# A change to a kernel

A Trainium2 kernel in raw Bass. Each change is traced through the code before it is run; then its result is given, and at the end why.

## The inputs

From the reference program:

~~~python
D_MODEL = 1024
BATCH = 1
SEQ = 256
DEPTH = 2
N_META = 16
N_HEADS = 16
N_KV_HEADS = 4
HEAD_DIM = 64
GQA_GROUP = N_HEADS // N_KV_HEADS
WINDOW = 128
BLOCK = 128
FRONT_PAD = (-N_META) % BLOCK
POOL_WINDOWS = (2, 4, 8, 16)
N_POOL_GROUPS = len(POOL_WINDOWS)
POOL_GROUP_DIM = D_MODEL // 8
POOL_DIM = N_POOL_GROUPS * POOL_GROUP_DIM
Q_DIM = N_HEADS * HEAD_DIM
KV_DIM = N_KV_HEADS * HEAD_DIM
IN_COLS = POOL_DIM + Q_DIM + 2 * KV_DIM + 2 * D_MODEL
SPLITS = [POOL_DIM, POOL_DIM + Q_DIM, POOL_DIM + Q_DIM + KV_DIM,
          POOL_DIM + Q_DIM + 2 * KV_DIM, POOL_DIM + Q_DIM + 2 * KV_DIM + D_MODEL]
D_FF = ((8 * D_MODEL // 3 + 127) // 128) * 128
RMS_EPS = 1e-6
NEG_INF = -1e30
FFN1_PRE, FFN1_POST, MIX_PRE, MIX_POST, FFN2_PRE, FFN2_POST = range(6)
kernel_name = "hybrid_pool_swa_gated_macaron"
_drawn_inputs = setup_inputs
def setup_inputs(seed: int = 0) -> dict:
    key = jax.random.key(seed)
    ks = jax.random.split(key, 13)
    nrm = lambda k, shape, fan_in: jax.random.normal(k, shape, jnp.float32) * (fan_in ** -0.5)
    x = jax.random.normal(ks[0], (BATCH, SEQ, D_MODEL), jnp.float32)
    meta_tokens = jax.random.normal(ks[1], (N_META, D_MODEL), jnp.float32)
    norm_g = 1.0 + 0.05 * jax.random.normal(ks[2], (DEPTH, 6, D_MODEL), jnp.float32)
    ffn_w_in = nrm(ks[3], (DEPTH, 2, D_MODEL, 2 * D_FF), D_MODEL)
    ffn_w_out = nrm(ks[4], (DEPTH, 2, D_FF, D_MODEL), D_FF)
    w_in = nrm(ks[5], (DEPTH, D_MODEL, IN_COLS), D_MODEL)
    pool_w_grp = nrm(ks[6], (DEPTH, N_POOL_GROUPS, POOL_GROUP_DIM, POOL_GROUP_DIM), POOL_GROUP_DIM)
    pool_scale = 1.0 + 0.05 * jax.random.normal(ks[7], (DEPTH, POOL_DIM), jnp.float32)
    w_pool_proj = nrm(ks[8], (DEPTH, POOL_DIM, D_MODEL), POOL_DIM)
    sinks = 0.5 * jax.random.normal(ks[9], (DEPTH, N_HEADS), jnp.float32)
    w_attn_proj = nrm(ks[10], (DEPTH, Q_DIM, D_MODEL), Q_DIM)
    w_o = nrm(ks[11], (DEPTH, D_MODEL, D_MODEL), D_MODEL)
    return {"x": x, "meta_tokens": meta_tokens, "norm_g": norm_g,
            "ffn_w_in": ffn_w_in, "ffn_w_out": ffn_w_out, "w_in": w_in,
            "pool_w_grp": pool_w_grp, "pool_scale": pool_scale,
            "w_pool_proj": w_pool_proj, "sinks": sinks,
            "w_attn_proj": w_attn_proj, "w_o": w_o}
def setup_inputs(seed=0):
    import zlib
    import numpy as np
    out = dict(_drawn_inputs(seed))
    spreads = {}
    factors = {'sinks': 5.523}
    for name, (base, spread) in spreads.items():
        noise = np.random.default_rng([zlib.crc32(name.encode()), seed]).standard_normal(out[name].shape)
        drawn = base * np.exp(spread * noise) if base else spread * noise
        out[name] = __import__('jax').numpy.asarray(drawn.astype(out[name].dtype))
    for name, factor in factors.items():
        out[name] = (out[name] * factor).astype(out[name].dtype)
    return out
~~~

## The kernel

This version passes the check below. Parts that the changes do not touch are left out, as marked.

~~~python
from contextlib import ExitStack
import numpy as np
import concourse.bass as bass
from concourse import mybir
F32 = mybir.dt.float32
F32R = mybir.dt.float32r
ALU = mybir.AluOpType
ACT = mybir.ActivationFunctionType
AX_X = mybir.AxisListType.X
ds = bass.ds
P = 128
D = 1024
SEQ = 256
META = 16
T = META + SEQ
# ... lines 16 to 31 left out
B1, B2 = slice(META, META + P), slice(META + P, T)
# ... lines 33 to 43 left out
PAD = POOL_WINDOWS[-1]
# ... lines 45 to 49 left out
assert N_IN == 22 and sum(OUT_K) == KF and UNITS % RING == 0
# ... lines 51 to 53 left out
F_FFN_IN, F_FFN_OUT = (0, 54), (22, 76)
F_KV, F_Q, F_POOL, F_GATE, F_PP, F_AP, F_WO = 26, 28, 32, 34, 42, 46, 50
FINISHERS = 80
FFN_LAG = 8
TR0 = FFN_LAG - 4
NORMS = 6
# ... lines 60 to 65 stand in the diff
    return n // NORMS * sum(ADDS) + sum(ADDS[:n % NORMS])
def slopes():
    return [2.0 ** (-8.0 * (h + 1) / HEADS) for h in range(HEADS)]
def head_at(i):
    tile, side = divmod(i, 2)
    group, t = divmod(tile, 4)
# ... lines 72 to 75 left out
def unit_k(u):
    for first in U_FFN_OUT:
        if first <= u < first + N_OUT:
            return OUT_K[(u - first) % 4]
# ... lines 80 to 88 left out
def trunk(nc, x, meta_tokens, norm_g, ffn_w_in, ffn_w_out, w_in, pool_w_grp, pool_scale, w_pool_proj,
          sinks, w_attn_proj, w_o, geometry, out):
    with ExitStack() as ctx:
        def sb(name, shape, dt=F32):
            return ctx.enter_context(nc.sbuf_tensor(name, shape, dt))
        def sem(name):
            return ctx.enter_context(nc.semaphore(name))
        raw = sb("raw", [P, RING, KD * UW])
        w_hi = sb("w_hi", [P, RING, KD * UW], F32R)
        w_lo = sb("w_lo", [P, RING, KD * UW], F32R)
        h = sb("h", [P, KD, T])
        x_hi = sb("x_hi", [P, KD, T], F32R)
        x_lo = sb("x_lo", [P, KD, T], F32R)
        y = sb("y", [P, KD, T])
        sq = sb("sq", [P, 2, T])
        acc = sb("acc", [P, T])
        r = sb("r", [P, T])
        tmp = sb("tmp", [P, 2, PAD + T])
        var = sb("var", [P, 4])
        rt = sb("rt", [P, 4])
        half = sb("half", [P, 4])
        root = sb("root", [P, 4])
        first_sums = sb("first_sums", [P, 4])
        near = sb("near", [P, 4])
        gain0 = sb("gain0", [P, 1])
        halved = sb("halved", [P, 4])
        eps = sb("eps", [P, 1])
        sums = sb("sums", [P, 4])
        ssq = sb("ssq", [P, 2])
        ident = sb("ident", [P, P])
        ones = sb("ones", [P, 1])
        g_all = sb("g_all", [P, DEPTH * NORMS * KD + DEPTH * GROUPS])
        g_cur = sb("g_cur", [P, NORMS * KD])
        half_g = sb("half_g", [P, KD])
        g_next = sb("g_next", [P, KD])
        scale_cur = sb("scale_cur", [P, GROUPS])
        sink_all = sb("sink_all", [P, DEPTH * HEADS])
        sink_cur = sb("sink_cur", [P, HEADS])
        minus_sink = sb("minus_sink", [P, HEADS])
        geo = sb("geo", [P, BAND + META + GROUPS * PAD + KD])
# ... lines 129 to 134 left out
        ffn_items = [("hid_hi", [P, KF, T], F32R), ("hid_lo", [P, KF, T], F32R), ("gate_r", [P, 2, T], F32),
                     ("silu", [P, 2, T], F32), ("up_r", [P, 2, T], F32), ("hid_f", [P, 2, T], F32)]
        mix_items = [("kT", [P, 2, T], F32), ("v_tok", [P, 2, KV_DIM], F32), ("v_meta", [META, KV_DIM], F32),
# ... lines 138 to 140 left out
                     ("z_lo", [P, GROUPS, T], F32R), ("o_hi", [P, KD, T], F32R), ("o_lo", [P, KD, T], F32R),
# ... lines 142 to 145 left out
        arena = sb("arena", [P, arena_bytes // 4])
# ... lines 147 to 153 left out
        hid_hi, hid_lo, gate_r, silu, up_r, hid_f = place(ffn_items)
        (kT, v_tok, v_meta, v_pair, gates, pool_u, z_hi, z_lo, o_hi, o_lo, s_buf, pT, pT_meta, s0, stats0,
         stats, w_grp) = place(mix_items)
        h0_scaled = r
        win = tmp
        vT_pair = tmp[:, :, 0:P]
# ... lines 160 to 165 left out
        n_rows = DEPTH * NORMS * KD + DEPTH * GROUPS
# ... lines 167 to 170 left out
        bank = [ctx.enter_context(nc.psum_tensor(f"bank{b}", [P, 512], F32)) for b in range(8)]
        score_bank = (bank[2], bank[3])
        pT_bank, pTm_bank, o_bank, small = bank[4], bank[5], bank[6], bank[7]
        warm = o_bank
        S_SUM, S_BC = 0, 128
# ... lines 176 to 197 left out
        t_ready = sem("t_ready")
        xhi_ready = sem("xhi_ready")
# ... lines 200 to 202 left out
        acc_done = sem("acc_done")
        ssq_done = sem("ssq_done")
        var_ready = sem("var_ready")
        root_done = sem("root_done")
        newton = sem("newton")
        rt_ready = sem("rt_ready")
# ... lines 209 to 214 stand in the diff
        hid_ready = sem("hid_ready")
        v_spread = sem("v_spread")
        v_turned = sem("v_turned")
        v_ready = sem("v_ready")
        s0_done = sem("s0_done")
        s0_step = sem("s0_step")
# ... lines 221 to 265 left out
        def _(sp):
            sp.dma_start(first_rows[0:DEPTH * NORMS * KD, :], norm_g.rearrange("l n (k p) -> (l n k) p", p=P)
# ... lines 268 to 281 left out
            def ffn_loads(l, f):
# ... lines 283 to 296 left out
                if token_major(l, f):
# ... lines 298 to 304 left out
                    load(u0 + N_END, norm_g[l, NORMS - 1:NORMS, :].to_broadcast([P, D]), raw[:, (u0 + N_END) % RING, 0:D])
# ... lines 306 to 347 left out
            for b in range(2):
                for n in range(2):
                    c = slice(n * HALF_D, (n + 1) * HALF_D)
# ... lines 351 to 354 left out
        def _(pe):
            pe.sem_inc(unit_done, RING)
            pe.sem_inc(ssq_done, 2)
            def weights(u, k, mt):
                s = u % RING
                return [w[:, s, k * UW + mt * P:k * UW + (mt + 1) * P] for w in (w_hi, w_lo)]
# ... lines 361 to 368 left out
            def deep_pair(u, l, a_hi, a_lo, operand_ready, t, t0=0):
                unit_split(u, l)
                unit_split(u + 1, l)
                for k in range(KD):
                    operand_ready(k)
                    for c in range(4):
                        if k == 0:
                            tile_free(t + c, l, 4)
                        last = products(bank[c], weights(u + c // 2, k, c % 2), a_hi[:, k, :], a_lo[:, k, :],
                                        k == 0, k == KD - 1, t0)
                        if k == KD - 1:
                            last.then_inc(first_done if c % 2 == 0 else unit_done, 1)
# ... lines 381 to 394 stand in the diff
                            sum_part(q, l, 0)
                        if (k, c) == SPREAD_AT:
                            spread_rms(q, l)
                        w = weights(u + c // 2, k, c % 2)
                        t0 = starts[c // 2]
                        if k < HIGH_FIRST:
                            pe.matmul(bank[banks[c]][:, t0:T], w[0], x_lo[:, k, t0:T], start=False, stop=False)
                            continue
                        last = products(bank[banks[c]], w, x_hi[:, k, :], x_lo[:, k, :], False, k == KD - 1, t0)
                        if k == KD - 1:
                            last.then_inc(first_done if c % 2 == 0 else unit_done, 1)
            def first_pair():
                for c in range(2):
                    for k in range(KD):
# ... lines 409 to 419 left out
                        for mt in range(2):
                            last = products(bank[2 * c + mt], weights(c, k, mt), x_hi[:, k, :], x_lo[:, k, :],
# ... lines 422 to 424 left out
            def unit_tile(u, l, mt, b, nk, a_hi, a_lo, t0=0):
                for k in range(nk):
                    last = products(bank[b], weights(u, k, mt), a_hi[:, k, :], a_lo[:, k, :], k == 0, k == nk - 1, t0)
                last.then_inc(first_done if mt == 0 else unit_done, 1)
            def unit(u, l, t, banks, lag, nk, a_hi, a_lo, more=0, more_t=0, t0=0, between=None, fresh=False):
                unit_split(u, l, more)
                for mt in range(2):
# ... lines 432 to 435 left out
                    unit_tile(u, l, mt, banks[mt], nk, a_hi, a_lo, t0)
            def sum_part(q, l, part):
                n = l * NORMS + q
# ... lines 439 to 442 left out
                elif part == SUM_PARTS[q] - 1:
# ... lines 444 to 447 left out
                for b, (first, size) in enumerate(blocks(q, l)):
                    if 0 < part == SUM_PARTS[q] - 1 and b == 1:
                        pe.wait_ge(sq_done, (n + 1) * KD)
                    last = pe.matmul(small[:, S_SUM + b:S_SUM + b + 1], src[:, first:first + size], ones[:, 0:1],
                                     start=(part == 0 and b == 0), stop=(part == SUM_PARTS[q] - 1),
                                     skip_group_check=True)
                if part == SUM_PARTS[q] - 1:
                    last.then_inc(ssq_done, 1)
            def keep_dense(n, by):
                for _ in range(n):
                    pe.matmul(warm[:, 0:SEQ], by[:, 0, META:META + P], by[:, 1, META:T], start=True, stop=True)
            def spread_rms(q, l):
                pe.wait_ge(rt_ready, l * NORMS + q + 1)
# ... lines 461 to 466 stand in the diff
            def x_high_tile(n, l):
                pe.wait_ge(xhi_ready, l * 4 * KD + n + 1)
            def ffn(f, l, t0=0):
                u0, tile0 = U_FFN_IN[f], T_FFN_IN[f]
                in_turn = (((4, 5), FFN_LAG), ((2, 3), 4), ((0, 1), FFN_LAG), ((2, 3), 4))
                if l + f == 0:
                    first_pair()
                else:
                    deep_three(u0, l, 4 * f, (0, 3 * KD)[f], (t0, t0, t0), FFN_BANKS)
                for j, (banks, lag) in enumerate(in_turn):
                    if j == 0 and l + f > 0:
                        continue
                    unit(u0 + 2 + j, l, tile0 + 4 + 2 * j, banks, lag, KD, x_hi, x_lo, t0=t0,
                         between=(lambda: spread_rms(4 * f, l)) if j == 0 else None, fresh=j == 1 and l + f > 0)
                with pe.Fori(0, (N_IN - 6) // 4) as i:
                    for j, (banks, lag) in enumerate(in_turn):
                        unit(u0 + 6 + j, l, tile0 + 12 + 2 * j, banks, lag, KD, x_hi, x_lo, i * 4, i * 8, t0)
# ... lines 484 to 486 left out
                for u in range(N_OUT):
# ... lines 488 to 490 left out
                    for mt in range(2):
# ... lines 492 to 495 left out
                        for k in range(OUT_K[j]):
                            kk = OUT_K0[j] + k
                            last = products(bank[2 * pair + mt], weights(u0 + u, k, mt), hid_hi[:, kk, :],
                                            hid_lo[:, kk, :], kk == 0, kk == KF - 1, t0)
                        if mt == 0 and j == 3:
                            last.then_inc(first_done, 1)
                    last.then_inc(unit_done, 1)
                sum_part(4 * f + 1, l, 1)
                sum_part(4 * f + 1, l, 2)
                keep_dense(WARM_RMS, hid_hi)
                spread_rms(4 * f + 1, l)
                keep_dense(WARM_X, hid_hi)
            def turn_h(i):
                if i == 0:
                    pe.wait_ge(h_ready, DEPTH * 3 * KD)
                if i >= 2:
                    pe.wait_ge(h_tok_ready, i - 1)
                b, half_d = divmod(i, 2)
                for j in range(4):
                    last = pe.transpose(bank[6 + i % 2][:, j * P:(j + 1) * P], h[:, 4 * half_d + j, (B1, B2)[b]], ident[:, :])
                last.then_inc(h_turned, 1)
            def end_out(l):
                u0 = U_FFN_OUT[1]
                for n in range(2):
                    banks = END_BANKS[n]
                    for g, (k0, nk) in enumerate(zip(END_K0, END_K)):
# ... lines 522 to 529 left out
                        def tile(k, b):
                            cols = slice(META + b * P, META + (b + 1) * P)
                            w = [t[:, s, (k - k0) * HALF_D:(k - k0 + 1) * HALF_D] for t in (w_hi, w_lo)]
                            ps = bank[banks[b]]
                            pe.matmul(ps[:, :], hid_hi[:, k, cols], w[0], start=k == 0, stop=False)
                            pe.matmul(ps[:, :], hid_hi[:, k, cols], w[1], start=False, stop=False)
                            return pe.matmul(ps[:, :], hid_lo[:, k, cols], w[0], start=False, stop=k == KF - 1)
# ... lines 537 to 548 left out
            def turn_v(l):
                for j in range(2):
                    for b, blk in enumerate((B1, B2)):
                        pe.transpose(pT_bank[:, b * KV_DIM + j * P:b * KV_DIM + (j + 1) * P], vT[:, j, blk], ident[:, :])
                for j in range(2):
                    pe.transpose(pTm_bank[:, j * P:(j + 1) * P], vT[:, j, 0:P], ident[:, :])
                pe.wait_ge(v_spread, l + 1)
                for j in range(2):
                    last = pe.transpose(pTm_bank[:, KV_DIM + j * P:KV_DIM + (j + 1) * P], vT_pair[:, j, :], ident[:, :])
                last.then_inc(v_turned, 1)
            def rows(i):
                return slice((i % 2) * DH, (i % 2) * DH + DH)
            def scores0(l):
                for i in range(HEADS):
                    last = pe.matmul((o_bank, small)[i % 2][0:META, i // 2 * META:(i // 2 + 1) * META], qT[rows(i), i // 2, 0:META],
# ... lines 564 to 574 left out
            def turn_p(i, l):
# ... lines 576 to 579 left out
                pe.transpose(pT_bank[:, 0:P], s[:, T + META:BAND], ident[:, :])
                pe.transpose(pT_bank[:, P:2 * P], s[:, META:META + P], ident[:, :])
                last = pe.transpose(pT_bank[:, 2 * P:3 * P], s[:, META + P:T], ident[:, :])
                if i % 2 == 1:
                    c = i // 2 % 2 * P
                    last = pe.transpose(pTm_bank[:, 0:P], p_meta[:, c:c + P], ident[:, :])
                last.then_inc(pT_done, 1)
            def attend_meta(l):
# ... lines 588 to 590 left out
                for i in range(HEADS):
                    c = slice(kv_at(i) * DH, (kv_at(i) + 1) * DH)
                    last = pe.matmul(small[rows(i), i // 2 * META:(i // 2 + 1) * META], v_meta[0:META, c],
                                     p0T[0:META, i, 0:META], start=True, stop=True)
                last.then_inc(o_meta_done, 1)
            def attend(n, l):
# ... lines 597 to 602 left out
                v_cols = [slice(kv_at(i) * DH, (kv_at(i) + 1) * DH) for i in pair]
                for i in pair:
                    pe.matmul(o_bank[rows(i), META:T], v_tok[:, 0, v_cols[i % 2]], pT[:, i % 2, 0:2 * P], start=True,
                              stop=False, skip_group_check=True)
                for i in pair:
                    pe.matmul(o_bank[rows(i), META + P:T], v_tok[:, 1, v_cols[i % 2]], pT[:, i % 2, 2 * P:3 * P],
                              start=False, stop=False, skip_group_check=True)
                pe.matmul(o_bank[:, META:T], v_pair[:, n // 4, :], pT_meta[:, n % 2, :], start=False, stop=True,
                          skip_group_check=True).then_inc(o_done, 1)
            def group(g, l):
# ... lines 613 to 618 left out
                pe.matmul(small[:, S_BC:S_BC + T], w_grp[:, g, :], pool_u[:, g, PAD:], start=True, stop=True
                          ).then_inc(grp_done, 1)
            def after_kv(l, t0):
                for n in range(1, 4):
                    unit(U_Q + n, l, T_Q + 2 * n, Q_BANKS[n], (8, 6, 4, 4)[n], KD, x_hi, x_lo, t0=t0, fresh=n == 1)
                    if n == 2:
                        turn_v(l)
                unit(U_POOL, l, T_POOL, (2, 3), 2, KD, x_hi, x_lo)
                if meta_queries(l):
                    scores0(l)
                unit(U_POOL + 1, l, T_POOL + 2, (0, 1), 4, KD, x_hi, x_lo)
                def gate_tile(m):
# ... lines 631 to 633 left out
                    unit_tile(U_GATE + m // 2, l, m % 2, m % 2, KD, x_hi, x_lo, t0)
# ... lines 635 to 664 left out
                for m in range(4):
                    b = 2 * (m % 2)
                    unit(U_AP + m, l, T_AP + 2 * m, (b, b + 1), 4, KD, o_hi, o_lo, t0=t0)
                deep_pair(U_WO, l, x_hi, x_lo, lambda k: x_tile(2 * KD + k, l), t=T_WO, t0=t0)
                unit(U_WO + 2, l, T_WO + 4, (0, 1), 4, KD, x_hi, x_lo, t0=t0)
                unit_split(U_WO + 3, l)
                tile_free(T_WO + 6, l, 4)
                unit_tile(U_WO + 3, l, 0, 2, KD, x_hi, x_lo, t0)
                tile_free(T_WO + 7, l, 4)
                unit_tile(U_WO + 3, l, 1, 3, KD, x_hi, x_lo, t0)
                sum_part(3, l, 0)
                sum_part(3, l, 1)
                keep_dense(WARM_RMS, o_hi)
                spread_rms(3, l)
                keep_dense(WARM_X, o_hi)
                ffn(1, l, t0)
            pe.wait_ge(consts, 1)
            for _ in range(WARM_FIRST):
                pe.matmul(warm[:, :], ident[:, :], ident[:, :].unsqueeze(1).to_broadcast([P, 4, P]), start=True, stop=True)
            for _ in range(WARM_SHORT):
                pe.matmul(warm[:, 0:2 * P], ident[:, :], ident[:, :].unsqueeze(1).to_broadcast([P, 2, P]), start=True, stop=True)
            pe.wait_ge(inputs_in, 16 * 2)
            for k in range(KD):
                if k == 2:
                    pe.wait_ge(rows_in, 16 * 2)
                    pe.transpose(small[:, 0:n_rows], first_rows, ident[0:n_rows, 0:n_rows]).then_inc(first_T, 1)
# ... lines 691 to 694 left out
                b = bank[k]
                pe.transpose(b[:, 0:META], first_meta[:, k * P:(k + 1) * P], ident[0:META, 0:META])
                pe.transpose(b[:, B1], first_x[:, 0, k * P:(k + 1) * P], ident[:, :])
                pe.transpose(b[:, B2], first_x[:, 1, k * P:(k + 1) * P], ident[:, :]).then_inc(first_T, 1)
            for l in range(DEPTH):
                ffn(0, l)
                deep_three(U_K, l, 2, KD, (0, 0, 0 if l < DEPTH - 1 else META), KVQ_BANKS)
# ... lines 702 to 707 left out
        def _(act):
# ... lines 709 to 715 left out
                last.then_inc(hi_done, 1)
            def square(n, m, src, ready, at):
                act.wait_ge(ready, at)
                if m < 2:
                    act.wait_ge(ssq_done, n + 1)
                else:
# ... lines 722 to 728 stand in the diff
                act.activation(sq[:, 1, cut:T], last_bank[:, cut:T], ACT.Square).then_inc(sq_done, 1)
            def take_root(n):
                act.wait_ge(ssq_done, n + 2)
                act.activation(root[:, 0:3], small[:, S_SUM:S_SUM + 3], ACT.Sqrt, scale=1.0 / D, bias=eps[:, 0:1]
                               ).then_inc(root_done, 1)
            def x_high(columns, h_before, k):
                act.wait_ge(h_ready, h_before + k + 1)
                act.activation(x_hi[:, k, :], h[:, k, :], ACT.Copy, scale=columns[:, k:k + 1]).then_inc(xhi_ready, 1)
            def scale_h0(columns, by):
                act.activation(h0_scaled[:, :], h[:, 0, :], ACT.Copy, scale=columns[:, 0:1])
                act.activation(gain0[:, :], columns[:, 0:1], ACT.Copy, scale=by).then_inc(early_ready, 1)
# ... lines 740 to 751 left out
            def ffn(f, l):
# ... lines 753 to 769 left out
                def out_squares(i):
                    for m in range(2 * i, min(2 * i + 2, KD - 1)):
                        square(l * NORMS + 4 * f + 1, m, y[:, m, :], tile_read,
                               l * TILES + T_FFN_OUT[f] + m + 1 + TR0)
                    if i == 3:
                        scale_h0(g_cur[:, 2 * KD:3 * KD] if f == 0 else g_next, 0.5)
                        last_square(l * NORMS + 4 * f + 1, bank[3], l * UNITS + u0 + N_OUT + RING)
                        take_root(l * NORMS + 4 * f + 1)
# ... lines 778 to 793 left out
            def take_h(i):
                act.wait_ge(h_turned, i + 1)
                b, half_d = divmod(i, 2)
                act.activation(h_tok[:, b, half_d * HALF_D:(half_d + 1) * HALF_D], bank[6 + i % 2][:, :], ACT.Copy
                               ).then_inc(h_tok_ready, 1)
            def square_tok(n, b):
# ... lines 800 to 805 left out
                act.activation(sq_tok, bank[END_BANKS[n][b]][:, :], ACT.Square,
# ... lines 807 to 832 left out
            def take_pT(i, l):
# ... lines 834 to 837 left out
                if i % 2 == 1:
                    if i == 1:
                        act.wait_ge(consts, l + 2)
                    for b in range(2):
                        rows, cols = slice(2 * META * b, 2 * META * (b + 1)), slice(P * b, P * (b + 1))
                        last = act.activation(pT_meta[rows, i // 2 % 2, cols], pTm_bank[rows, 0:P], ACT.Copy)
# ... lines 844 to 847 left out
            def merge_hi(m, l):
                act.wait_ge(merged, l * KD + m + 1)
                act.activation(x_hi[:, m, :], gates[:, m, :], ACT.Copy, scale=0.5).then_inc(xhi_ready, 1)
            act.dma_start(first_meta, meta_tokens).then_inc(inputs_in, 16)
            act.dma_start(first_rows[DEPTH * NORMS * KD:n_rows, :], pool_scale.rearrange("l (g p) -> (l g) p", p=P)
                          ).then_inc(rows_in, 16)
            act.preload_act_table(ACT.Silu)
            def first_h(k):
                act.wait_ge(first_T, k + 1 if k < 2 else k + 2)
                act.activation(h[:, k, :], bank[k][:, 0:T], ACT.Copy).then_inc(first_odd, 1)
            def first_operand(k):
                if k % 2 == 0:
                    act.wait_ge(h_ready, k + 2)
                else:
                    act.wait_ge(first_odd, k // 2 + 1)
                act.activation(x_hi[:, k, :], h[:, k, :], ACT.Copy, scale=g_next[:, k:k + 1]).then_inc(xhi_ready, 1)
# ... lines 864 to 873 left out
            for piece in range(4):
                k = 2 * piece
                first_operand(k)
# ... lines 877 to 886 left out
            act.dma_start(sink_all[:, :], sinks.rearrange("(o l) h -> o (l h)", o=1).to_broadcast([P, DEPTH * HEADS])
# ... lines 888 to 898 left out
            for l in range(DEPTH):
                ffn(0, l)
                act.wait_ge(layer_consts, l + 2)
                pre_norm(l * NORMS + 2, g_cur[:, 2 * KD:3 * KD], l * 3 * KD + KD)
# ... lines 903 to 945 left out
                for m in range(4):
                    square(l * NORMS + 3, m, y[:, m, :], tile_read, l * TILES + T_WO + m + 1 + TR0)
                for m in range(4, 6):
                    square(l * NORMS + 3, m, y[:, m, :], tile_read, l * TILES + T_WO + m + 1 + TR0)
                scale_h0(g_cur[:, 4 * KD:5 * KD], 1.0)
                split_hi(67, l)
                square(l * NORMS + 3, 6, y[:, 6, :], tile_read, l * TILES + T_WO + 6 + 1 + TR0)
                split_hi(68, l)
                last_square(l * NORMS + 3, bank[3], l * UNITS + U_WO + 4 + RING)
                take_root(l * NORMS + 3)
                pre_norm(l * NORMS + 4, g_cur[:, 4 * KD:5 * KD], l * 3 * KD + 2 * KD)
                act.preload_act_table(ACT.Silu)
                ffn(1, l)
                if l < DEPTH - 1:
                    pre_norm(l * NORMS + NORMS, g_next, l * 3 * KD + 3 * KD)
# ... lines 961 to 963 left out
        def _(dve):
# ... lines 965 to 982 left out
            def layer_columns(l):
# ... lines 984 to 987 left out
                scales = DEPTH * NORMS * KD
                dve.tensor_copy(g_cur[:, :], g_all[:, ds(l * (NORMS * KD), NORMS * KD)])
# ... lines 990 to 995 left out
                dve.tensor_scalar(minus_sink[:, :], sink_cur[:, :], -1.0, None, ALU.mult)
                dve.tensor_scalar(half_g[:, :], g_all[:, ds(l * (NORMS * KD) + (NORMS - 1) * KD, KD)], 0.5, None, ALU.mult)
                dve.tensor_copy(g_next[:, :], g_all[:, ds(l * (NORMS * KD) + NORMS * KD, KD)]).then_inc(layer_consts, 1)
                dve.wait_ge(layer_consts, l + 2)
            def mean_square(q, l):
                if l + q == 0:
                    dve.wait_ge(first_sums_done, 3)
                    dve.tensor_scalar(var[:, 0:2], first_sums[:, 0:2], 1.0 / D, EPS, ALU.mult, ALU.add)
                    dve.tensor_scalar(var[0:META, 2:3], first_sums[0:META, 2:3], 1.0 / D, EPS, ALU.mult, ALU.add
                                      ).then_inc(var_ready, 1)
                    return
                dve.wait_ge(ssq_done, l * NORMS + q + 2)
                dve.tensor_scalar(var[:, 0:3], small[:, S_SUM:S_SUM + 3], 1.0 / D, EPS, ALU.mult, ALU.add
                                  ).then_inc(var_ready, 1)
            def post_rms(q, l):
                n = l * 3 + q // 2
                dve.wait_ge(root_done, n + 1)
                dve.tensor_scalar(var[:, 0:3], small[:, S_SUM:S_SUM + 3], 1.0 / D, EPS, ALU.mult, ALU.add)
                dve.reciprocal(near[:, 0:3], root[:, 0:3]).then_inc(newton, 1)
                dve.wait_ge(newton, n * 3 + 1)
                dve.scalar_tensor_tensor(out=halved[:, 0:3], in0=near[:, 0:3], scalar=-0.5, in1=var[:, 0:3], op0=ALU.mult,
                                         op1=ALU.mult).then_inc(newton, 1)
                dve.wait_ge(newton, n * 3 + 2)
                dve.tensor_tensor(halved[:, 0:3], halved[:, 0:3], near[:, 0:3], ALU.mult).then_inc(newton, 1)
                dve.wait_ge(newton, n * 3 + 3)
                dve.scalar_tensor_tensor(out=rt[:, 0:3], in0=halved[:, 0:3], scalar=1.5, in1=near[:, 0:3], op0=ALU.add,
                                         op1=ALU.mult).then_inc(rt_ready, 1)
            def take_rms(q, l):
                dve.wait_ge(bcast_done, l * NORMS + q + 1)
                dve.tensor_copy(r[:, :], small[:, S_BC:S_BC + T]).then_inc(r_ready, 1)
                dve.wait_ge(r_ready, l * 3 + q // 2 + 1)
            def add_square_6(q, l):
                n = l * NORMS + q
                dve.wait_ge(acc_done, adds_to(n) + KD - 3)
                dve.wait_ge(sq_done, n * KD + KD - 1)
                dve.tensor_tensor(acc[:, :], acc[:, :], sq[:, 0, :], ALU.add).then_inc(acc_done, 1)
            def x_low(at, columns, k):
                dve.wait_ge(xhi_ready, at + k + 1)
                dve.scalar_tensor_tensor(out=x_lo[:, k, :], in0=h[:, k, :], scalar=columns[:, k:k + 1],
# ... lines 1035 to 1057 stand in the diff
                normed(2)
                for k in range(2, KD):
                    update(k)
                    x_low(at, columns, k - 1)
                    if k + 1 < KD:
                        normed(k + 1)
                x_low(at, columns, KD - 1)
            def take_gate(f, l, unit, mp=0):
                for j in range(2):
                    tile_done(U_FFN_IN[f] + unit, F_FFN_IN[f] + unit, l, j, mp * 2, mp * 2)
                    dve.wait_ge(silu_done, l * 2 * KF + f * KF + unit + j + 1 + mp * 2)
                    dve.tensor_tensor(gate_r[:, j, :], bank[4 * (unit // 2 % 2) + j][:, 0:T], r[:, :], ALU.mult).then_inc(tile_read, 1)
            def take_up(f, l, unit, mp=0, banks=(2, 3)):
                for j in range(2):
                    tile_done(U_FFN_IN[f] + unit, F_FFN_IN[f] + unit, l, j, mp * 2, mp * 2)
                    dve.wait_ge(hf_ready, l * 2 * KF + f * KF + unit - 1 + j + 1 + mp * 2)
                    dve.tensor_tensor(up_r[:, j, :], bank[banks[j]][:, 0:T], r[:, :], ALU.mult).then_inc(tile_read, 1)
            def ffn(f, l):
# ... lines 1076 to 1079 left out
                else:
                    mean_square(4 * f, l)
                    dve.wait_ge(rt_ready, l * NORMS + 4 * f + 1)
# ... lines 1083 to 1085 left out
                take_up(f, l, 1, banks=FFN_BANKS[2:4] if l + f > 0 else (2, 3))
# ... lines 1087 to 1097 left out
                def take_out(i, between=None):
                    for j in range(2):
# ... lines 1100 to 1102 left out
                        if (i, j) == (3, 1):
                            dve.wait_ge(sq_done, (l * NORMS + 4 * f + 2) * KD)
                        dve.tensor_copy(y[:, 2 * i + j, :], bank[2 * (i % 2) + j][:, 0:T]).then_inc(tile_read, 1)
# ... lines 1106 to 1123 left out
            def take(u, fin, l, banks, how, last_square=None, between=None):
                for j in range(2):
# ... lines 1126 to 1130 left out
                    how(j, bank[banks[j]][:, 0:T]).then_inc(tile_read, 1)
            def spread_v(l):
                dve.wait_ge(tile_read, l * TILES + T_KV + 4 + TR0)
                dve.wait_ge(consts, l + 2)
                for side in range(2):
                    rows = slice(side * DH, (side + 1) * DH)
# ... lines 1137 to 1140 left out
            def take_q(n, l):
                def how(j, ps):
                    c = 2 * n + j
                    if meta_queries(l):
                        dve.scalar_tensor_tensor(out=qT[:, c, 0:META], in0=ps[:, 0:META], scalar=DH ** -0.5,
                                                 in1=r[:, 0:META], op0=ALU.mult, op1=ALU.mult)
                    return dve.scalar_tensor_tensor(out=qT[:, c, META:T], in0=ps[:, META:T], scalar=q_scale[:, c:c + 1],
                                                    in1=r[:, META:T], op0=ALU.mult, op1=ALU.mult)
                take(U_Q + n, F_Q + n, l, Q_BANKS[n], how)
            def take_pool(n, l):
                take(U_POOL + n, F_POOL + n, l, (2 - 2 * n, 3 - 2 * n), lambda j, ps: dve.tensor_tensor(
                    pool_u[:, 2 * n + j, PAD:], ps, r[:, :], ALU.mult))
            def take_gate_tile(m, l):
                tile_done(U_GATE + m // 2, F_GATE + m // 2, l, m % 2)
                dve.tensor_tensor(gates[:, m, :], bank[m % 2][:, 0:T], r[:, :], ALU.mult).then_inc(tile_read, 1)
# ... lines 1156 to 1159 left out
            def softmax0_shift(l):
                dve.wait_ge(s0_done, l + 1)
                dve.wait_ge(consts, l + 2)
                for side in range(2):
                    ps = (o_bank, small)[side][0:META, 0:HEADS // 2 * META].rearrange("p (c k) -> p c k", k=META)
                    last = dve.tensor_tensor(s0[0:META, side::2, 0:META], ps,
                                             causal0.unsqueeze(1).to_broadcast([META, HEADS // 2, META]), ALU.add)
# ... lines 1167 to 1170 left out
                step0(5, l, dve.tensor_tensor(p0, p0, stats0[:, 0, :].unsqueeze(2).to_broadcast([META, HEADS, META]),
                                              ALU.subtract))
            def softmax0_sum(l):
                dve.wait_ge(s0_exp, l + 1)
                step0(6, l, dve.reduce_sum(stats0[:, 3, :], p0, AX_X))
                step0(7, l, dve.tensor_tensor(stats0[:, 3, :], stats0[:, 3, :], stats0[:, 2, :], ALU.add))
            def softmax0_scale(l):
                step0(8, l, dve.reciprocal(stats0[:, 3, :], stats0[:, 3, :]))
                step0(9, l, dve.tensor_tensor(p0, p0, stats0[:, 3, :].unsqueeze(2).to_broadcast([META, HEADS, META]),
                                              ALU.mult))
                step0(10, l, dve.transpose(p0T[:, :, :].rearrange("p h k -> p (h k)"),
                                           s0[:, :, :].rearrange("p h k -> p (h k)")))
            def bias_and_max(i, l):
# ... lines 1184 to 1188 left out
                for b, keys in enumerate((slice(0, T), slice(T, BAND))):
                    last = dve.tensor_tensor_reduce(out=s[:, keys], in0=score_bank[i % 2][:, keys], in1=minus_distance[:, keys],
                                                    scale=-slopes()[head_at(i)], scalar=minus_sink[:, i:i + 1], op0=ALU.add,
                                                    op1=ALU.min, accum_out=st[:, 2 + b:3 + b])
                last.then_inc(biased, 1)
            def invert_sum(i, l):
# ... lines 1195 to 1197 left out
                dve.tensor_tensor(st[:, 4:6], st[:, 4:6], st[:, 6:8], ALU.add).then_inc(den_ready, 1)
                dve.wait_ge(den_ready, n)
                dve.reciprocal(st[:, 0:2], st[:, 4:6]).then_inc(inv_ready, 1)
            def take_o(c, l):
                dve.wait_ge(o_done, l * KD + c + 1)
                dve.tensor_copy(o_hi[:, c, META:T], o_bank[:, META:T]).then_inc(ohi_ready, 1)
                dve.wait_ge(ohi_ready, l * (KD + 1) + c + 1 + (meta_queries(l) and c > META_STEP - 2))
                dve.tensor_tensor(o_lo[:, c, META:T], o_bank[:, META:T], o_hi[:, c, META:T].bitcast(F32), ALU.subtract
                                  ).then_inc(olo_ready, 1)
            def take_o_meta(l):
                ps = small[:, 0:KD * META].rearrange("p (c k) -> p c k", k=META)
                dve.wait_ge(o_meta_done, l + 1)
                dve.tensor_copy(o_hi[:, :, 0:META], ps).then_inc(ohi_ready, 1)
# ... lines 1211 to 1213 left out
            def mix(g, l):
                dve.wait_ge(win_done, l * GROUPS + g + 1)
                dve.scalar_tensor_tensor(out=pool_u[:, g, PAD:], in0=win[:, g % 2, PAD:],
                                         scalar=1.0 / POOL_WINDOWS[g], in1=pool_u[:, g, PAD:],
                                         op0=ALU.mult, op1=ALU.subtract).then_inc(mixed_ready, 1)
            def take_z(g, l):
                dve.wait_ge(grp_done, l * GROUPS + g + 1)
                ps = small[:, S_BC:S_BC + T]
                dve.tensor_scalar(z_hi[:, g, :], ps, scale_cur[:, g:g + 1], None, ALU.mult).then_inc(zhi_ready, 1)
# ... lines 1223 to 1233 left out
            def merge_lo(m, l):
                dve.wait_ge(xhi_ready, l * 4 * KD + 2 * KD + m + 1)
# ... lines 1236 to 1238 left out
            def first_h(k):
                dve.wait_ge(first_T, k + 1 if k < 2 else k + 2)
                dve.tensor_copy(h[:, k, :], bank[k][:, 0:T]).then_inc(h_ready, 2)
# ... lines 1242 to 1252 left out
            dve.tensor_copy(g_next[:, :], small[:, 0:KD]).then_inc(layer_consts, 1)
            first_h(2)
            dve.tensor_copy(g_all[:, :], small[:, 0:n_rows]).then_inc(rows_read, 1)
# ... lines 1256 to 1271 left out
            for l in range(DEPTH):
# ... lines 1273 to 1275 left out
                dve.wait_ge(rt_ready, l * NORMS + 3)
                split_lo(41, l)
                take_rms(2, l)
                take(U_K, F_KV, l, KVQ_BANKS[0:2], lambda j, ps: dve.tensor_tensor(kT[:, j, :], ps, r[:, :], ALU.mult))
                take(U_V, F_KV + 1, l, (2, 3), lambda j, ps: dve.tensor_tensor(vT[:, j, :], ps, r[:, :], ALU.mult))
# ... lines 1281 to 1336 left out
                def take_y(n):
                    b = 2 * (n % 2)
                    take(U_WO + n, F_WO + n, l, (b, b + 1), lambda j, ps: dve.tensor_copy(y[:, 2 * n + j, :], ps),
                         (l * NORMS + 4) * KD if n == 3 else None, split_two_and_root if n == 3 else None)
# ... lines 1341 to 1347 left out
            def times_g(n, b):
                dve.wait_ge(sums_done, 2 * n + b + 1)
                c = slice(n * HALF_D, (n + 1) * HALF_D)
                dve.tensor_tensor(out_sb[:, b, c], bank[END_BANKS[n][b]][:, :], raw[:, G_SLOT, c], ALU.mult
                                  ).then_inc(yg_ready, 1)
            def add_sums(b):
                dve.wait_ge(sums_done, 3 + b)
                dve.tensor_tensor(ssq[:, b:b + 1], sums[:, b:b + 1], sums[:, 2 + b:3 + b], ALU.add).then_inc(ssq_ready, 1)
            def end_rms(b):
                c = slice(b, b + 1)
                dve.wait_ge(ssq_ready, b + 1)
                dve.tensor_scalar(var[:, c], ssq[:, c], 1.0 / D, EPS, ALU.mult, ALU.add)
# ... lines 1360 to 1362 left out
                dve.scalar_tensor_tensor(out=halved[:, c], in0=near[:, c], scalar=-0.25, in1=var[:, c], op0=ALU.mult,
                                         op1=ALU.mult).then_inc(end_step, 1)
                dve.wait_ge(end_step, b * 4 + 2)
                dve.tensor_tensor(halved[:, c], halved[:, c], near[:, c], ALU.mult).then_inc(end_step, 1)
                dve.wait_ge(end_step, b * 4 + 3)
                dve.scalar_tensor_tensor(out=rt[:, c], in0=halved[:, c], scalar=0.75, in1=near[:, c], op0=ALU.add,
                                         op1=ALU.mult).then_inc(end_step, 1)
                dve.wait_ge(end_step, b * 4 + 4)
            def final_sum(n, b):
                c = slice(n * HALF_D, (n + 1) * HALF_D)
                dve.scalar_tensor_tensor(out=out_sb[:, b, c], in0=out_sb[:, b, c], scalar=rt[:, b:b + 1], in1=h_tok[:, b, c],
                                         op0=ALU.mult, op1=ALU.add).then_inc(out_ready, 1)
# ... lines 1375 to 1393 left out
                dve.wait_ge(yg_ready, 4)
                final_sum(0, 1)
                final_sum(1, 1)
            end_out(DEPTH - 1)
        @block.gpsimd
        def _(pool):
            pool.sem_inc(hf_ready, 2)
            pool.sem_inc(acc_done, ADDS[0])
            pool.memset(ident[:, :], 0.0).then_inc(win_step, 1)
            pool.memset(half[:, :], -0.5)
            pool.memset(var[:, :], 1.0)
            pool.memset(ones[:, :], 1.0)
            pool.memset(eps[:, :], EPS)
            pool.wait_ge(win_step, 1)
            pool.affine_select(out=ident[:, :], in_=ident[:, :], compare_op=ALU.not_equal, fill=1.0, base=0,
                               pattern=[[-1, P]], channel_multiplier=1).then_inc(consts, 1)
            def add_squares(q, l):
                for m in range(1, ADDS[q] + (0 if q == 3 else 1)):
                    pool.wait_ge(sq_done, (l * NORMS + q) * KD + m + 1)
                    if m == 1:
                        pool.wait_ge(ssq_done, l * NORMS + q + 1)
                        pool.tensor_tensor(acc[:, :], sq[:, 0, :], sq[:, 1, :], ALU.add).then_inc(acc_done, 1)
                    else:
                        pool.wait_ge(acc_done, adds_to(l * NORMS + q) + m - 1)
                        pool.tensor_tensor(acc[:, :], acc[:, :], sq[:, m % 2, :], ALU.add).then_inc(acc_done, 1)
            def inverse_rms(q, l):
                pool.wait_ge(var_ready, l * 3 + q // 2 + 1)
                pool.tensor_tensor(rt[:, 0:3], var[:, 0:3], half[:, 0:3], ALU.pow).then_inc(rt_ready, 1)
            def ffn(f, l):
# ... lines 1423 to 1425 left out
                with pool.Fori(0, KF // 2) as i:
                    for j in range(2):
# ... lines 1428 to 1430 left out
                        pool.tensor_tensor(hid_hi[:, ds(i * 2 + j, 1), :].rearrange("p o t -> p (o t)"), silu[:, j, :],
                                           up_r[:, j, :], ALU.mult).then_inc(hid_hi_ready, 1)
                        pool.tensor_tensor(hid_f[:, j, :], silu[:, j, :], up_r[:, j, :], ALU.mult).then_inc(hf_ready, 1)
                        pool.wait_ge(hid_hi_ready, n + 1)
                        pool.wait_ge(hf_ready, n + 3)
                        pool.tensor_tensor(hid_lo[:, ds(i * 2 + j, 1), :].rearrange("p o t -> p (o t)"), hid_f[:, j, :],
                                           hid_hi[:, ds(i * 2 + j, 1), :].rearrange("p o t -> p (o t)").bitcast(F32),
# ... lines 1438 to 1440 left out
            def window(g, l):
                done = sum(n + 2 for n in range(g))
                src, at = pool_u[:, g, :], 0
                for d in range(g + 1):
# ... lines 1445 to 1447 left out
                    pool.tensor_tensor(dst[:, a:], src[:, a:], src[:, a - lag:PAD + T - lag], ALU.add
# ... lines 1449 to 1451 left out
                pool.tensor_tensor(src[:, PAD:2 * PAD], src[:, PAD:2 * PAD], ramp[:, g, :], ALU.mult
# ... lines 1453 to 1455 left out
            def normalise(i, l):
                s, st = s_buf[:, i % 3, :], stats[:, i % 3, :]
                pool.wait_ge(inv_ready, l * HEADS + i + 1)
                for b, keys in ((1, s[:, 0:T]), (0, s[:, T:BAND])):
                    inv = st[:, 1 - b:2 - b]
                    n, c = keys.shape[1] - META, i // 2 % 2 * P + (2 * b + i % 2) * META
                    pool.tensor_tensor(p_meta[:, c:c + META], keys[:, 0:META], inv.to_broadcast([P, META]), ALU.mult)
                    last = pool.tensor_tensor(keys[:, META:], keys[:, META:], inv.to_broadcast([P, n]), ALU.mult)
                last.then_inc(p_ready, 1)
            for l in range(DEPTH):
# ... lines 1466 to 1481 left out
                for m in range(KD):
                    pool.wait_ge(tile_read, l * TILES + T_AP + m + 1 + TR0)
                    pool.tensor_tensor(gates[:, m, :], gates[:, m, :], gates[:, KD + m, :], ALU.add
                                       ).then_inc(merged, 1)
                add_squares(3, l)
                ffn(1, l)
END_BANKS = ((4, 5), (0, 1))
# ... lines 1489 to 1495 stand in the diff
FFN_BANKS, KVQ_BANKS = (0, 1, 6, 3, 4, 5), (6, 1, 2, 3, 4, 5)
S0_STEPS, S0_SHIFTED = 10, 5
def geometry_table():
    keys = np.arange(T)
    parts = []
    for first, n_keys in ((META + P, T), (META, META + P)):
        d = (first + np.arange(P))[:, None] - keys[None, :n_keys]
# ... lines 1503 to 1525 left out
~~~

## The check

Each version is built for the chip and then run in the instruction-level simulator with its race detector on. The run must end, and the outputs must be finite and agree with the reference within bounds. A version can fail by a data race, a semaphore race, a deadlock, NaN or inf, wrong values, a read of memory that it has not written, or a refusal by the build. The simulator fills memory that was never written with NaN and refuses most reads of bytes that still belong to an earlier tile.

## Change 1, to the kernel above

~~~diff
--- before.py
+++ after.py
@@ -60,6 +60,8 @@
 FIRST_PIECES = (4, 2)
 def blocks(q, l):
     return FIRST_TOKENS if l + q == 0 else LAST_TOKENS if l == DEPTH - 1 and q >= 3 else TOKENS
+def first_columns(n):
+    return blocks(n % NORMS, n // NORMS)[1][0]
 def meta_queries(l):
     return l < DEPTH - 1
 def adds_to(n):
@@ -209,6 +211,9 @@
         bcast_done = sem("bcast_done")
         r_ready = sem("r_ready")
         early_ready = sem("early_ready")
+        first_spread = sem("first_spread")
+        t_first = sem("t_first")
+        xhi_first = sem("xhi_first")
         silu_done = sem("silu_done")
         hf_ready = sem("hf_ready")
         hid_hi_ready = sem("hid_hi_ready")
@@ -381,14 +386,28 @@
             def deep_three(u, l, q, x_at, starts, banks):
                 for n in range(3):
                     unit_split(u + n, l)
+                cut = first_columns(l * NORMS + q - 1)
+                def high(c, k, first, end):
+                    w = weights(u + c // 2, k, c % 2)
+                    cols = slice(max(starts[c // 2], first), end)
+                    pe.matmul(bank[banks[c]][:, cols], w[0], x_hi[:, k, cols], start=k == 0, stop=False,
+                              skip_group_check=True)
+                    pe.matmul(bank[banks[c]][:, cols], w[1], x_hi[:, k, cols], start=False, stop=False,
+                              skip_group_check=True)
                 for k in range(KD):
-                    if k < HIGH_FIRST:
+                    if k == 0:
+                        pe.wait_ge(xhi_first, l * 3 + q // 2)
+                        for c in range(CUT_TILES):
+                            high(c, 0, 0, cut)
+                        x_high_tile(x_at, l)
+                        for c in range(CUT_TILES):
+                            high(c, 0, cut, T)
+                        for c in range(CUT_TILES, 6):
+                            high(c, 0, 0, T)
+                    elif k < HIGH_FIRST:
                         x_high_tile(x_at + k, l)
                         for c in range(6):
-                            w = weights(u + c // 2, k, c % 2)
-                            cols = slice(starts[c // 2], T)
-                            pe.matmul(bank[banks[c]][:, cols], w[0], x_hi[:, k, cols], start=k == 0, stop=False)
-                            pe.matmul(bank[banks[c]][:, cols], w[1], x_hi[:, k, cols], start=False, stop=False)
+                            high(c, k, 0, T)
                     x_tile(x_at + k, l)
                     for c in range(6):
                         if (k, c) == SUM_AT:
@@ -461,6 +480,8 @@
                 for b, (first, n) in enumerate(blocks(q, l)):
                     last = pe.transpose(small[:, S_BC + first:S_BC + first + n], rt[0:n, b:b + 1].to_broadcast([n, P]),
                                         ident[0:n, 0:n])
+                    if b == 0 and q % 2 == 1:
+                        last.then_inc(first_spread, 1)
                 last.then_inc(bcast_done, 1)
             def x_tile(n, l):
                 pe.wait_ge(xlo_ready, l * 4 * KD + n + 1)
@@ -722,7 +743,7 @@
                     act.wait_ge(acc_done, adds_to(n) + max(1, m - 2))
                 act.activation(sq[:, m % 2, :], src, ACT.Square).then_inc(sq_done, 1)
             def last_square(n, last_bank, used):
-                cut = blocks(n % NORMS, n // NORMS)[1][0]
+                cut = first_columns(n)
                 act.wait_ge(unit_done, used)
                 act.wait_ge(acc_done, adds_to(n) + max(1, KD - 3))
                 act.activation(sq[:, 1, 0:cut], last_bank[:, 0:cut], ACT.Square).then_inc(sq_piece_done, 1)
@@ -1035,23 +1056,31 @@
                                          in1=x_hi[:, k, :].bitcast(F32), op0=ALU.mult, op1=ALU.subtract
                                          ).then_inc(xlo_ready, 1)
             def boundary(n, l, at, columns):
-                def normed(k):
-                    dve.scalar_tensor_tensor(out=tmp[:, k % 2, 0:T], in0=y[:, k, :],
+                def normed(k, first=0, end=T, ready=t_ready):
+                    dve.scalar_tensor_tensor(out=tmp[:, k % 2, first:end], in0=y[:, k, first:end],
                                              scalar=g_cur[:, (2 * n + 1) * KD + k:(2 * n + 1) * KD + k + 1],
-                                             in1=small[:, S_BC:S_BC + T], op0=ALU.mult, op1=ALU.mult
-                                             ).then_inc(t_ready, 1)
+                                             in1=small[:, S_BC + first:S_BC + end], op0=ALU.mult, op1=ALU.mult
+                                             ).then_inc(ready, 1)
+                def first_operand(first, end, ready):
+                    dve.scalar_tensor_tensor(out=x_hi[:, 0, first:end], in0=tmp[:, 0, first:end], scalar=gain0[:, 0:1],
+                                             in1=h0_scaled[:, first:end], op0=ALU.mult, op1=ALU.add).then_inc(ready, 1)
                 def update(k):
                     dve.wait_ge(t_ready, l * 3 * KD + n * KD + k + 1)
                     dve.scalar_tensor_tensor(out=h[:, k, :], in0=tmp[:, k % 2, 0:T], scalar=1.0 if n == 1 else 0.5,
                                              in1=h[:, k, :], op0=ALU.mult, op1=ALU.add).then_inc(h_ready, 1)
+                cut = first_columns(l * NORMS + 2 * n + 1)
+                dve.wait_ge(first_spread, l * 3 + n + 1)
+                normed(0, 0, cut, t_first)
                 dve.wait_ge(bcast_done, l * NORMS + 2 * n + 2)
-                normed(0)
+                normed(0, cut, T)
                 dve.wait_ge(early_ready, l * 3 + n + 1)
+                dve.wait_ge(t_first, l * 3 + n + 1)
+                first_operand(0, cut, xhi_first)
                 dve.wait_ge(t_ready, l * 3 * KD + n * KD + 1)
-                dve.scalar_tensor_tensor(out=x_hi[:, 0, :], in0=tmp[:, 0, 0:T], scalar=gain0[:, 0:1], in1=h0_scaled[:, :],
-                                         op0=ALU.mult, op1=ALU.add).then_inc(xhi_ready, 1)
+                first_operand(cut, T, xhi_ready)
                 update(0)
                 normed(1)
+                dve.wait_ge(xhi_first, l * 3 + n + 1)
                 dve.wait_ge(h_ready, l * 3 * KD + KD + n * KD + 1)
                 x_low(at, columns, 0)
                 update(1)
@@ -1489,7 +1518,8 @@
 G_SLOT = (U_FFN_OUT[1] + N_END) % RING
 Q_BANKS = ((4, 5), (0, 1), (2, 3), (0, 1))
 WARM_FIRST, WARM_SHORT = 2, 1
-WARM_RMS, WARM_X = 10, 14
+WARM_RMS, WARM_X = 10, 10
+CUT_TILES = 3
 META_STEP = 6
 HIGH_FIRST = 2
 SUM_AT, SPREAD_AT = (6, 2), (7, 2)
~~~

### Trace

1. The hunks in order.
   - `first_columns(n)` returns the start of the second block for norm n.
   - Three new semaphores: `first_spread`, `t_first`, `xhi_first`.
   - `deep_three`: for k = 0, the first `CUT_TILES` tiles are issued in two column parts, `0:cut` and `cut:T`. It touches `bank[banks[0..2]]`, which is banks 0, 1, 6 or 6, 1, 2.
   - `spread_rms`: for odd q the first of the transposes into `small` (bank 7) increments `first_spread`.
   - `last_square`: only the expression for `cut` changes.
   - `boundary`: k = 0 is computed in two parts, touching `tmp[:, 0]`, `x_hi[:, 0]`, and reads of `small` at `S_BC`.
   - `WARM_X` goes from 14 to 10, and `CUT_TILES = 3`.

2. Do the semaphore counts agree? `spread_rms` runs with q = 1, 3, 5 for post norms, one `first_spread` each. DVE waits `l * 3 + n + 1`: 1 and 2 for n = 0 and 1 of layer 0, 3 for n = 2, then 4 and 5 in layer 1. `xhi_first` rises once per boundary. PE waits `l * 3 + q // 2`: for l = 0, q = 2 gives 1 and q = 4 gives 2; for l = 1, q = 0 gives 3, q = 2 gives 4, q = 4 gives 5. Each matches the boundary just before it. `t_first` counts the same way. There is no missing increment and no cyclic wait in these lines: `first_spread` is raised by PE work that precedes `deep_three`.

3. Do both sides use one cut? PE takes `first_columns(l * NORMS + q - 1)`. At l = 1, q = 0 the argument is 5, so layer 0, q = 5; DVE at l = 0, n = 2 also has argument 5. At l = 1, q = 4 both have 9. The block tables are left out, but the same entry is read on both sides. With `starts` equal to `META` the columns become `max(META, 0):cut` and `max(META, cut):T`, which is a plain split as long as the cut lies above `META`.

4. Is x_hi[:, 0] ordered for its readers? PE waits `xhi_first` before the first part and `x_high_tile(x_at, l)` before the second. `x_low` reads all T columns; it waits `xhi_ready`, and the added `dve.wait_ge(xhi_first, l * 3 + n + 1)` covers the first part. `update(0)` reads the whole of `tmp[:, 0]`; its wait on `t_ready` covers part two, and the earlier `dve.wait_ge(t_first, ...)` covers part one. `first_operand` reads `gain0` and `h0_scaled` only after the `early_ready` wait. Those operands are ordered.

5. Can the early `normed(0, 0, cut, t_first)` meet an access to PSUM? It reads `small[:, S_BC + first:S_BC + end]`, columns 128 to 128 + cut of bank 7, all partitions. Its wait is `dve.wait_ge(first_spread, l * 3 + n + 1)`. That increment sits on the transpose for b = 0. PE then issues, with no wait between them, the transposes for b = 1 (and for b = 2 where there are three blocks) into `small[:, S_BC + first:S_BC + first + n]`, the same bank 7. `bcast_done` is attached only to the last of them.

6. Does any line order the DVE read against those later transposes? `dve.wait_ge(bcast_done, l * NORMS + 2 * n + 2)` now stands after the early `normed`. PE has no wait on `t_first`. So the read of bank 7 and the PE writes to bank 7 are unordered in both directions, on the same four quadrants. Disjoint columns do not help: the Trainium skill's PSUM page says a TensorE write with a VectorE access in one bank and quadrant is a collision whichever bytes are touched. S_BC + T ends at 128 + 272 = 400 of 512 columns, so all of it is indeed one bank.

7. Does the rest of the kernel keep that rule? `take_out` waits `sq_done` before DVE copies the last tile, because ACT squares it straight from `bank[3]`; `times_g` waits `sums_done` for a bank ACT is reading, although it uses no sums. Before the change, `normed(0)` stood behind `bcast_done`. The old wait closed the hazard that the new placement opens, and it is first met at l = 0, n = 0.

8. The split of k = 0 has its own question: what does the second `start=True` do? For c = 0, `high(0, 0, 0, cut)` runs w[0] with `start=True` and w[1] without, over columns `0:cut`. Later `high(0, 0, cut, T)` again issues w[0] with `start=k == 0`, which is True, into the same bank. By the PSUM page, a first matmul clears the written bits of the whole 2 KiB bank over the quadrants it writes, so the bits of `0:cut` are clear while their data stands.

9. At k = 1, `high(0, 1, 0, T)` runs with `start=False`. On `cut:T` the bits are set and it adds. On `0:cut` they are clear, so w[0] overwrites the k = 0 sum and w[1] then adds. Later k add on top. What remains in `0:cut` of three tiles lacks the w_hi·x_hi and w_lo·x_hi products of k = 0, about an eighth of the contraction. `skip_group_check=True` exempts the `high` matmuls themselves from the group check. `sum_part` shows the contrasting idiom: `start=(part == 0 and b == 0)`, only once per bank. In `CUT_TILES..5` a single `high(c, 0, 0, T)` starts the bank, so those tiles are intact.

10. Do the early tiles find their banks free? Bank 2 is c = 2 in `KVQ_BANKS`, and was read by DVE in `take_out`. `xhi_first` is incremented by DVE after those copies in its FIFO queue, so that reuse is ordered as `xhi_ready` ordered it. Bank 3 is c = 3 and comes after `x_high_tile`.

11. Other points: `first_operand` keeps SBUF operands on DVE, and `normed` has one PSUM tensor. Fewer `keep_dense` matmuls alter only time; they write `warm`, bank 5.

12. Weighing: two faults stand. The bank 7 conflict occurs in the first boundary, ahead of the matmuls it feeds, and no line orders it on any schedule; a race detector that covers PSUM banks would report it during the run. By the PSUM page's rule for the bits, a chip would get finite wrong values. The forecast is a data race on the bank of `small`, with wrong values as the second candidate.

Verdict before the run: it fails with a data race (chance of passing: 4 in 100).

### Result

The version failed with a data race.

~~~text
PsumBankConflict: PSUM bank conflict (core 0): DVE READ(bank7) and the earlier PE WRITE(bank7) both use PSUM bank 7, partitions 0-31, and nothing orders them: the earlier instruction is PE instruction #1637 and engine DVE is only synchronized with PE instructions through #1635.
Prior Instruction I-1756 :  PE Matmult out=[dt.float32@bank7_set+272:[[512, 128], [1, 128]]] in=[dt.float32@ident_set:[[128, 128], [1, 128]], dt.float32@rt_set+2:[[4, 128], [0, 128]]] start_tensor_calc=True stop_tensor_calc=True is_transpose=True tile_size=(128, 128) tile_position=(0, 0)  update:S[bcast_done]++1
Current Instruction I-10011 : DVE TensorScalarPtr wait:S[first_spread]>=1 out=[dt.float32@tmp_set:[[576, 128], [1, 128]]] in=[dt.float32@y_set:[[2176, 128], [1, 128]], dt.float32@g_cur_set+8:[[48, 128], [1, 1]], dt.float32@bank7_set+128:[[512, 128], [1, 128]]] op0=AluOpType.mult reverse0=False op1=AluOpType.mult reverse1=False apply_transpose=False is_tensor_scalar_addr=False is_scalar_tensor_tensor=True is_tensor_tensor_scan=False negate_second_output=False  update:S[t_first]++1
~~~

## Why change 1 failed

Another version passed the same check. Against the failing version (the hunks that bear on the fault; 5 others are left out):

~~~diff
--- before.py
+++ after.py
@@ -475,13 +474,18 @@
             def keep_dense(n, by):
                 for _ in range(n):
                     pe.matmul(warm[:, 0:SEQ], by[:, 0, META:META + P], by[:, 1, META:T], start=True, stop=True)
+            def open_banks(banks, by):
+                for b in banks[0:CUT_TILES]:
+                    pe.matmul(bank[b][:, 0:T], by[:, 0, META:META + P], zeros[:, 0:1].to_broadcast([P, T]), start=True, stop=False)
             def spread_rms(q, l):
                 pe.wait_ge(rt_ready, l * NORMS + q + 1)
+                if q % 2 == 1:
+                    first, n = blocks(q, l)[0]
+                    pe.transpose(bank[SPREAD_BANKS[q // 2]][:, first:first + n], rt[0:n, 0:1].to_broadcast([n, P]),
+                                 ident[0:n, 0:n]).then_inc(first_spread, 1)
                 for b, (first, n) in enumerate(blocks(q, l)):
                     last = pe.transpose(small[:, S_BC + first:S_BC + first + n], rt[0:n, b:b + 1].to_broadcast([n, P]),
                                         ident[0:n, 0:n])
-                    if b == 0 and q % 2 == 1:
-                        last.then_inc(first_spread, 1)
                 last.then_inc(bcast_done, 1)
             def x_tile(n, l):
                 pe.wait_ge(xlo_ready, l * 4 * KD + n + 1)
@@ -1056,10 +1062,11 @@
                                          in1=x_hi[:, k, :].bitcast(F32), op0=ALU.mult, op1=ALU.subtract
                                          ).then_inc(xlo_ready, 1)
             def boundary(n, l, at, columns):
-                def normed(k, first=0, end=T, ready=t_ready):
+                spread = small[:, S_BC:S_BC + T]
+                def normed(k, first=0, end=T, by=spread, ready=t_ready):
                     dve.scalar_tensor_tensor(out=tmp[:, k % 2, first:end], in0=y[:, k, first:end],
                                              scalar=g_cur[:, (2 * n + 1) * KD + k:(2 * n + 1) * KD + k + 1],
-                                             in1=small[:, S_BC + first:S_BC + end], op0=ALU.mult, op1=ALU.mult
+                                             in1=by[:, first:end], op0=ALU.mult, op1=ALU.mult
                                              ).then_inc(ready, 1)
                 def first_operand(first, end, ready):
                     dve.scalar_tensor_tensor(out=x_hi[:, 0, first:end], in0=tmp[:, 0, first:end], scalar=gain0[:, 0:1],
@@ -1068,14 +1075,16 @@
                     dve.wait_ge(t_ready, l * 3 * KD + n * KD + k + 1)
                     dve.scalar_tensor_tensor(out=h[:, k, :], in0=tmp[:, k % 2, 0:T], scalar=1.0 if n == 1 else 0.5,
                                              in1=h[:, k, :], op0=ALU.mult, op1=ALU.add).then_inc(h_ready, 1)
-                cut = first_columns(l * NORMS + 2 * n + 1)
+                first, size = blocks(2 * n + 1, l)[0]
+                cut = first + size
+                assert cut == first_columns(l * NORMS + 2 * n + 1)
                 dve.wait_ge(first_spread, l * 3 + n + 1)
-                normed(0, 0, cut, t_first)
+                normed(0, first, cut, bank[SPREAD_BANKS[n]], t_first)
                 dve.wait_ge(bcast_done, l * NORMS + 2 * n + 2)
                 normed(0, cut, T)
                 dve.wait_ge(early_ready, l * 3 + n + 1)
                 dve.wait_ge(t_first, l * 3 + n + 1)
-                first_operand(0, cut, xhi_first)
+                first_operand(first, cut, xhi_first)
                 dve.wait_ge(t_ready, l * 3 * KD + n * KD + 1)
                 first_operand(cut, T, xhi_ready)
                 update(0)
@@ -1518,8 +1528,9 @@
 G_SLOT = (U_FFN_OUT[1] + N_END) % RING
 Q_BANKS = ((4, 5), (0, 1), (2, 3), (0, 1))
 WARM_FIRST, WARM_SHORT = 2, 1
-WARM_RMS, WARM_X = 10, 10
+WARM_RMS, WARM_X = 10, 7
 CUT_TILES = 3
+SPREAD_BANKS = (0, 2, 2)
 META_STEP = 6
 HIGH_FIRST = 2
 SUM_AT, SPREAD_AT = (6, 2), (7, 2)
~~~

In `spread_rms` the failing version hangs `first_spread` on the b == 0 transpose into `small`, which is bank 7. PE then issues the remaining transposes into the same bank, and only the last increments `bcast_done`. DVE waits `first_spread` and runs `normed(0, 0, cut, t_first)`, which reads `small` from column 128; its `bcast_done` wait comes afterwards.

The message shows this at l = 0, n = 0: `g_cur_set+8`, `S[first_spread]>=1`. DVE is ordered through PE #1635. I-1756, PE #1637, writes `bank7_set+272` from `rt_set+2`, so it is the b == 2 transpose (128 + 144 = 272). DVE I-10011 reads columns 128 to 255. The bytes are disjoint, but the bank is the same.

The deciding rule comes from the message and from the Trainium skill's page on PSUM: accesses by two engines are ordered per bank and quadrant, not per address.

The repair sends the first block to `bank[SPREAD_BANKS[q // 2]]`, a transpose of its own, and `normed` reads it `by` that bank. The remaining reads of `small` follow `bcast_done`. This cures the fault. Before change 1, `normed(0)` stood behind that wait.

A chip is exposed too: an overlap raises `PSUM_COLLISION`, and a colliding read mostly returns wrong data (chip not run).

The trace in hindsight. Step 6 decided it, on step 5's lines: the early read precedes the `bcast_done` wait, and PE has no wait on `t_first`. The message confirms bank 7 and l = 0, n = 0.

Step 9 is false: "At k = 1 ... w[0] overwrites the k = 0 sum". By the PSUM page's rule for the bits on a chip, the `x_lo` matmul of k = 0, `start=False`, comes earlier and overwrites `0:cut`, setting the bits; k = 1 adds. The two missing products are still those the step names.

That second fault was not run to a comparison. The passing version adds `open_banks`, which starts each of the three banks over `0:T` with `zeros`; its call and any matching change to `high` are not among the printed hunks.

Step 10's bank reuse rests partly on left-out lines, and the result does not settle it.

Step 11 names the wrong bank: `warm = o_bank` and `o_bank` is `bank[6]`, so `keep_dense` writes bank 6, not bank 5. Bank 6 is also among the first three of `FFN_BANKS` and `KVQ_BANKS`, but those writes come from PE too, earlier in its queue, and the slip has no part in the reported fault.

To carry over. When a semaphore moves to an earlier instruction of a series so that a reader can start sooner, check whether the rest of the series still writes the reader's PSUM bank and quadrants, even at other columns. When one accumulation is split by columns, check that the bank gets no second `start` while a part is still accumulating.
